# A change to a kernel

A Trainium2 kernel in raw Bass. Each change is traced through the code before it is run; then its result is given, and at the end why.

## The inputs

From the reference program:

~~~python
D_MODEL = 1024
BATCH = 1
SEQ = 256
DEPTH = 1
GRID_W = 64
CTX_LEN = 256
EPS = 1e-6
DN_HEADS = 4
DN_DK = 128
DN_DV = 128
DN_KEY = DN_HEADS * DN_DK
DN_VAL = DN_HEADS * DN_DV
DN_CONV = 3
CHUNK = 64
SC_WIDTH = 512
SC_CONV = 3
FN_GROUPS = 4
FN_GROUP_DIM = 128
FN_WIDTH = FN_GROUPS * FN_GROUP_DIM
N_BRANCH = 3
D_FF = ((8 * D_MODEL // 3 + 255) // 256) * 256
IN_SIZES = (2 * DN_KEY + DN_VAL, DN_VAL, 4 * DN_HEADS, 3 * SC_WIDTH, FN_WIDTH)
N_IN = 2 * DN_KEY + DN_VAL + DN_VAL + 4 * DN_HEADS + 3 * SC_WIDTH + FN_WIDTH
DEPTH_2 = 2
HEAD_DIM = 64
ROPE_BASE = 10000.0
CHUNK_2 = 128
D_RET = D_MODEL // 2
D_MLSTM = D_MODEL // 2
H_RET = D_RET // HEAD_DIM
H_MLSTM = D_MLSTM // HEAD_DIM
CONV_W = 3
AB_IN = 4 * D_RET + 4 * D_MLSTM + 4 * H_MLSTM
AB_SPLITS = tuple(int(s) for s in np.cumsum([D_RET] * 4 + [D_MLSTM] * 4))
H_ATTN = D_MODEL // HEAD_DIM
H_KV = 4
GQA_G = H_ATTN // H_KV
WINDOW = 128
BLK = 128
ATTN_IN = D_MODEL + 2 * H_KV * HEAD_DIM
def setup_inputs(seed=0):
    out = dict(first_inputs(seed))
    for name, value in second_inputs(seed + 1).items():
        if name != "x":
            out[name + "_2"] = value
    return out
def setup_inputs(seed=0):
    import zlib
    import numpy as np
    out = dict(_drawn_inputs(seed))
    spreads = {}
    factors = {'ctx': 12.032,
     'c_ctx': 20.693,
     'norm1_g': 6.198,
     'dn_a_log': 2.978,
     'dn_onorm_g': 35.307,
     'b_gate': 8.0,
     'norm2_g': 8.0,
     'final_g': 2.683,
     'norm_w_2': 5.555,
     'ret_norm_w_2': 8.0,
     'mlstm_conv_b_2': 64.0,
     'mlstm_norm_w_2': 46.26,
     'attn_q_norm_w_2': 21.458,
     'attn_k_norm_w_2': 8.0,
     'attn_sink_2': 8.0}
    for name, (base, spread) in spreads.items():
        noise = np.random.default_rng([zlib.crc32(name.encode()), seed]).standard_normal(out[name].shape)
        drawn = base * np.exp(spread * noise) if base else spread * noise
        out[name] = jnp.asarray(drawn.astype(out[name].dtype))
    for name, factor in factors.items():
        out[name] = (out[name] * factor).astype(out[name].dtype)
    return out
~~~

## The kernel

This version passes the check below. Parts that the changes do not touch are left out, as marked.

~~~python
import numpy as np
import concourse.bass as bass
import concourse.mybir as mybir
F32 = mybir.dt.float32
F32R = mybir.dt.float32r
ALU = mybir.AluOpType
ACT = mybir.ActivationFunctionType
AX = mybir.AxisListType
P = 128
D = 1024
KD = D // P
L = 256
T = 2 * L
CH = 128
NC = T // CH
# ... lines 16 to 22 left out
GROUPS = ((0, 8), (8, 8), (16, 6))
MODS = 3 * 24
MODS_FIRST = 9
# ... lines 26 to 31 stand in the diff
                  ("sconv", 12), ("onorm", 1), ("alog", 1), ("dtb", 1), ("eps", 1), ("eps64", 1), ("lgp", 8), ("lgb", 16),
                  ("mconv", 24), ("mcb", 8), ("gateb", 1), ("gatef", 1), ("retn", 4), ("mn", 4), ("qnw", 1), ("knw", 1),
                  ("sink", 16), ("poscol", 2), ("pick", 2), ("unused", 1)):
# ... lines 35 to 43 left out
CALL, NCALL = _columns((("ident", P), ("mean_d", P), ("ones", P), ("mean_128", P), ("mean_64", P), ("big_f", P),
                        ("big_b", P)))
C1, NC1 = _columns((("lev_f", (LV - 1) * 64), ("lev_b", (LV - 1) * 64), ("id64", 64), ("dft_ch", 2 * P), ("dft_tok", 4 * L)))
# ... lines 47 to 53 stand in the diff
ALL_POOL = ("z", "scc", "sx", "sb", "fn", "mg", "mv", "mo")
def make_plan():
    tile, chunks, entries, entry_of, fences = {}, [], [], {}, []
    def add(*key):
        tile[key] = len(tile)
# ... lines 59 to 97 left out
    def mod(count=1):
        for _ in range(count):
            n = mods[0]
            if n < MODS:
                chunk("mod", n)
                direct([("modrow", n)])
            if 0 < n <= MODS:
                add("modcol", n - 1)
            mods[0] += 1
# ... lines 107 to 154 left out
    for b, (gate, y) in enumerate((("g1", "ysc"), ("g2", "yfn"))):
# ... lines 156 to 158 left out
            split("w_gate", 4 * b + j, [(gate, 2 * j), (gate, 2 * j + 1)])
        for j in range(2):
# ... lines 161 to 198 stand in the diff
    add("oss", 1)
    use([("g0", 5)])
    add("osp", 0)
    add("osp", 1)
    split("w_gate", 11, [("g0", 6), ("g0", 7)])
# ... lines 204 to 264 left out
    def front(s):
        two = (2 * s, 2 * s + 1)
# ... lines 267 to 350 left out
def build(nc, dram, out):
# ... lines 352 to 355 left out
    def sb(name, shape, at=None, dt=F32):
        n = int(np.prod(shape[1:]))
        start = words[0] if at is None else at
        assert start + n <= limit, (name, start + n, limit)
        if at is None:
            words[0] += n
        return nc.alloc_sbuf_tensor_at(name, list(shape), dt, offset=base + 4 * start)
# ... lines 363 to 368 left out
    phase_at = words[0]
# ... lines 370 to 376 left out
    tiny = sb("tiny", [P, 320])
# ... lines 378 to 389 left out
    arena = words[0]
    def S(name):
        a, b = SMALL[name]
        return small[:, a:b]
# ... lines 394 to 403 left out
    qk = sb("qk", [P, 8, T], arena)
# ... lines 405 to 408 left out
    a2 = arena + 12288
# ... lines 410 to 415 left out
    fch = sb("fch", [P, 2, 4, 2, P], a2)
    fy = sb("fy", [P, 4, L], a2 + 6696)
    sgate = sb("sgate", [P, KD, L], a2 + 2600)
    rows = sb("rows", [P, 4, T], arena + 8192)
    sqr = sb("sqr", [P, 2, T], arena + 10240)
# ... lines 421 to 435 stand in the diff
    ogate = sqh[:, :, 0:L]
    zsave = sb("zsave", [P, 4, L], h_at - 4096)
# ... lines 438 to 520 left out
    def sem(name):
        if name not in named:
            named[name] = nc.alloc_semaphore(name)
        return named[name]
    def full(eng, *key):
        eng.wait_ge(psum_full, tile[key] + 1)
    def evacuated(eng, *key):
        eng.wait_ge(bank_free[tile[key] % BANKS], tile[key] // BANKS + 1)
    def bank(*key):
        return ps[:, tile[key] % BANKS, :]
    def free(ins, *key):
        ins.then_inc(bank_free[tile[key] % BANKS], 1)
# ... lines 533 to 555 left out
    def chunk_of(s):
        return (s, (1, 0, 3, 2)[s])
    def vbf(i):
        return B["vb"][:, i].rearrange("p a b -> p (a b)")
    def softplus_act(act, link, name, r, midway=None):
        act.wait_ge(sem(name + "_x"), 1)
        link(nc.scalar.activation(r[:, 1, :], r[:, 0, :], ACT.Abs))
        nc.scalar.activation(r[:, 1, :], r[:, 1, :], ACT.Exp, scale=-1.0).then_inc(sem(name + "_e"), 1)
# ... lines 564 to 568 left out
        V = nc.vector
# ... lines 570 to 579 left out
    def scan_dve(dve, src, dst, op, start, done):
        V = nc.vector
        for d in range(2):
            rr = slice(32 * d, 32 * d + 32)
            turn = 1 if d == 0 else -1
            for c in range(NC):
                tk = slice(CH * c, CH * c + CH)
# ... lines 587 to 605 left out
    def _(sp):
# ... lines 607 to 610 left out
        for n, ch in enumerate(chunks):
# ... lines 612 to 617 left out
            src = dram[ch["name"]][ch["i"]]
            sp.dma_start(raw[n % RAW][:, 0:src.shape[1]], src).then_inc(landed[n % RAW], 16)
# ... lines 620 to 632 left out
    def _(pool):
        link = linker(pool, "pool", pool_own)
        def lo(e):
            if entries[e]["by"]:
                pool.wait_ge(hi_ready, e + 1)
                nc.gpsimd.tensor_tensor(wl[e % SPLIT][:, 0:entries[e]["words"]], part(e),
                                        wh[e % SPLIT][:, 0:entries[e]["words"]].bitcast(F32),
                                        ALU.subtract).then_inc(lo_ready[1], 1)
# ... lines 641 to 716 left out
    def _(pe):
# ... lines 718 to 720 left out
        def begin(*key):
            t = tile[key]
            assert t == nexts[0], (key, t, nexts[0])
            nexts[0] += 1
            if t >= BANKS:
                pe.wait_ge(bank_free[t % BANKS], t // BANKS)
            return ps[:, t % BANKS, :]
        def close(ins):
            ins.then_inc(psum_full, 1)
# ... lines 730 to 737 left out
        def dense(key, xh, xl, nk, cols, before=None):
# ... lines 739 to 749 left out
        def by_token(what, half):
# ... lines 751 to 754 left out
            for c in range(NC):
                b = begin(what, half, c)
                tk = slice(CH * c, CH * c + CH)
# ... lines 758 to 797 left out
        def mod(count=1):
            for _ in range(count):
                mod_one()
        def square_sum(name, k, src=sqh):
# ... lines 802 to 823 left out
        def group_sums(key, w, src, groups=range(4)):
# ... lines 825 to 835 left out
        def group_spread(key, src, heads=1):
            b = begin(*key)
            for g in range(4):
                rows = (slice(0, P),) if heads == 1 else HALF
                for e, h in enumerate(rows):
                    r = 32 * g + 16 * e
                    ins = nc.tensor.matmul(b[h, P * g:P * g + P], ident[:, r:r + 1].to_broadcast([P, h.stop - h.start]),
                                           src, start=True, stop=True)
# ... lines 844 to 852 left out
        def behind(name, m, src=sqh):
# ... lines 854 to 875 left out
        def ffn(nm, norm_name, halves, early=None, after=None):
            cols = slice(T - L * halves, T)
            xh, xl = lambda k: h_hi[:, k, cols], lambda k: h_lo[:, k, cols]
            for g, (k0, nk) in enumerate(GROUPS):
# ... lines 880 to 893 left out
                for m in range(KD):
                    dense(("fo" + nm, KD * g + m), lambda k: gh[:, k, cols], lambda k: gl[:, k, cols], nk, cols,
                          (lambda k: pe.wait_ge(sem("g_split" + nm), k0 + k + 1)) if m == 0 else None)
# ... lines 897 to 934 left out
                ins = nc.tensor.matmul(b[:, 256 * t:256 * t + 256], fnT[:, g, P * t:P * t + P], K1("dft_ch"),
                                       start=True, stop=True)
# ... lines 937 to 958 left out
        for br, (gate, y, src) in enumerate((("g1", "ysc", scy), ("g2", "yfn", fy))):
# ... lines 960 to 962 left out
            for m in range(KD):
                if m % 4 == 0:
# ... lines 965 to 978 stand in the diff
                for i in hh:
                    r = 32 * d + i
# ... lines 981 to 993 stand in the diff
                    for hf, h in enumerate(HALF):
# ... lines 995 to 1001 stand in the diff
                    if lv == 1:
                        evacuated(pe, "X0T", n)
                    else:
                        evacuated(pe, "ZT", n, lv - 1)
                    b = begin("Y", n, lv)
# ... lines 1007 to 1011 left out
                for n in two:
# ... lines 1013 to 1023 left out
                    b = begin("Z", n, lv)
                    for i in hh:
                        for h in HALF:
                            ins = nc.tensor.matmul(b[h, 64 * i:64 * i + 64], Yc[h, n % 2, i, :],
                                                   Tmc[h, n % 2, i, :], start=True, stop=True)
                    close(ins)
                for n in two:
                    if lat and lv == 1:
                        tk = slice(CH * cs[n % 2], CH * cs[n % 2] + CH)
                        b = begin("KQ", n)
                        for i in hh:
# ... lines 1035 to 1040 stand in the diff
            for i in hh:
                for d, b in enumerate(bs):
                    near, far = HALF[d], HALF[1 - d]
                    ins = nc.tensor.matmul(b[near, 64 * i:64 * i + 64], B["A"][far, d, i, near],
# ... lines 1045 to 1050 stand in the diff
            bs = [begin("ZT", n, LV - 1) for n in two]
            for i in hh:
                for d, b in enumerate(bs):
                    near = HALF[d]
                    ins = nc.tensor.matmul(b[near, 64 * i:64 * i + 64], Tmc[near, d, i, :], Yc[near, d, i, :],
                                           start=True, stop=True)
# ... lines 1057 to 1102 stand in the diff
            group_sums(("oss", i), CA("mean_128")[:, 0:32], vbf(i))
        for m in range(5, KD):
            hdense(("g0", m), LAT)
# ... lines 1106 to 1128 left out
        for what, src, x in (("rswq", "rq", lq), ("rswk", "rk", lk)):
# ... lines 1130 to 1146 left out
        def scores(what, key, c):
            b = [begin(what, key, e) for e in range(2)]
            tk = slice(CH * c, CH * c + CH)
# ... lines 1150 to 1222 left out
        def rows_of(s):
            cc = chunk_of(s)
            lines = [slice(32 * d, 32 * d + 32) for d in range(2)]
            tk = [slice(CH * c, CH * c + CH) for c in cc]
# ... lines 1227 to 1388 left out
    def _(act):
        link = linker(act, "act", act_own)
        A = nc.scalar.activation
        eps = S("eps")
        modn = [0]
        def hi(e):
# ... lines 1395 to 1399 left out
            A(wh[e % SPLIT][:, 0:x["words"]], part(e), ACT.Copy).then_inc(hi_ready, 1)
        ahead = splitter(hi)
        def mod(count=1):
            for _ in range(count):
                n = modn[0]
                modn[0] += 1
                if n < MODS:
                    full(act, "modrow", n)
                    free(A(modrow[:, n % 2, :], bank("modrow", n)[:, 0:256], ACT.Copy), "modrow", n)
        def square(name, k, nm_res, dst=sqh):
# ... lines 1410 to 1420 left out
        def behind(name, m, of, nm_res, dst=sqh):
# ... lines 1422 to 1425 left out
        def shift(name, nidx, nm_res):
            lay, sec = nidx // 2, 3 * (nidx % 2)
            for k in range(KD):
                act.wait_ge(sem(name + "_mul"), k + 1)
                for r, cc in nm_res:
                    v = 0 if r is res_l else 1
                    ins = A(h_hi[:, k, cc], hraw[:, k % 4, cc], ACT.Identity,
                            bias=mods[:, lay, 8 * sec + k, v:v + 1])
                ins.then_inc(sem(name + "_hi"), 1)
        def decay(d, n):
            if d + n == 0:
                act.wait_ge(sem("ctx2_in"), 32)
            if n < 8:
                A((Wd if d == 0 else Wb)[:, 4 * (n % 2) + n // 2, :], K2("dist_f" if d == 0 else "dist_b"), ACT.Exp,
                  scale=S("lgb")[:, 8 * d + n:8 * d + n + 1])
            else:
                A(QD[:, d, n - 8, :], K2("pos_f" if d == 0 else "pos_b"), ACT.Exp,
                  scale=S("lgp")[:, 2 * (n - 8) + d:2 * (n - 8) + d + 1])
        CT, LT = (res_c, slice(0, L)), (res_l, slice(L, T))
        def final_squares(k):
            A(sqh[:, k, L:T], res_l[:, k, :], ACT.Square)
            A(sqh[:, k, 0:L], res_l[:, k, :], ACT.Square, scale=S("fing")[:, k:k + 1]).then_inc(sem("b1_sq"), 1)
        def ffn(nm, halves, early=None, after=None):
            c0 = T - L * halves
            for g, (k0, nk) in enumerate(GROUPS):
# ... lines 1451 to 1454 left out
                for j in range(k0, k0 + nk + 1):
# ... lines 1456 to 1458 left out
                    if j < k0 + nk:
                        ahead("fa" + nm, j)
                        full(act, "fa" + nm, j)
                        if j >= 4:
                            act.wait_ge(sem("g_split" + nm), j - 3)
# ... lines 1464 to 1466 left out
                    if j > k0:
                        i = j - 1
                        evacuated(act, "fb" + nm, i)
                        A(gh[:, i - k0, c0:T], sil[:, i % 4, c0:T], ACT.Copy).then_inc(sem("g_hi" + nm), 1)
# ... lines 1471 to 1483 left out
        A(S("cvec"), S("cvec"), ACT.Silu).then_inc(sem("cst_ready"), 1)
# ... lines 1485 to 1491 left out
        for m in range(13):
            if m < 12:
# ... lines 1494 to 1500 left out
                lat = bank("qkv", m)[:, 0:L] if only else bank("qkv", m)[:, L:T]
                free(A(cb[:, m % 3, L + 2:L + 2 + 4 * (GRID + 1)].rearrange("p (r w) -> p r w", r=4)[:, :, 0:GRID],
                       lat.rearrange("p (r w) -> p r w", r=4), ACT.Copy), "qkv", m)
            if m >= 1:
                i = m - 1
                dst = qk[:, i, :] if i < 8 else vT[:, i - 8, :]
# ... lines 1507 to 1516 left out
        A(rows[0:64, 0, :], bank("ba", 0)[0:64, :], ACT.Identity, bias=S("dtb")[0:64, :]).then_inc(sem("dsp_x"), 1)
# ... lines 1518 to 1522 left out
        for what in ("z", "scc", "sx", "sb", "fn"):
            for i in range(4):
                if i % 2 and what != "z":
# ... lines 1526 to 1531 left out
                    A(sqr[:, m % 2, cc], qk[:, m, cc], ACT.Square).then_inc(sem("l2_sq"), 1)
# ... lines 1533 to 1554 left out
        A(tiny[:, 64:96].rearrange("p (c x) -> p c x", c=NC)[:, :, 4:8], GT[:, :, 32:36],
          ACT.Exp).then_inc(sem("eG"), 1)
# ... lines 1557 to 1571 left out
        for gate, off, dst in (("g1", 8, gate0), ("g2", 16, sgate)):
            for m in range(8):
                ahead(gate, m)
# ... lines 1575 to 1601 stand in the diff
                    h = HALF[d] if lv == LV - 1 else slice(0, P)
                    full(act, "Y", n, lv)
                    free(A(Yc[h, d], bank("Y", n, lv)[h, 0:256].rearrange("p (h e) -> p h e", h=4), ACT.Copy),
                         "Y", n, lv)
                if lv == 2 and s % 2 == 0:
                    ahead("g0", s, depth=2)
                if lat and lv == 1:
# ... lines 1609 to 1632 stand in the diff
            A(B["vb"][:, i].rearrange("p (h a) b -> p h (a b)", h=2), oacc[:, 2 * i:2 * i + 2, :],
              ACT.Square).then_inc(sem("o_sq"), 1)
# ... lines 1635 to 1640 stand in the diff
        ahead("wo", 0, depth=2)
        mod(2)
        for k in range(KD):
            evacuated(act, "ydn", k)
            A(mgh[:, k, :], merged[:, k, :], ACT.Copy).then_inc(sem("mg_hi"), 1)
# ... lines 1646 to 1655 left out
        A(rc[:, 64:P], bank("ss", "b1")[:, 64:P], ACT.Sqrt, bias=eps).then_inc(sem("fin_eps"), 1)
# ... lines 1657 to 1660 left out
        A(rfin[:], bank("sp", "b1")[:, L:T], ACT.Copy).then_inc(sem("fin_copied"), 1)
        mod(2)
        shift("b1", 2, (CT, LT))
        for what, dst, sc in (("rq", lq, 1.0), ("rk", lk, 0.125)):
# ... lines 1665 to 1670 left out
        A(tin2[:, 0:16], tin2[:, 16:32], ACT.Exp).then_inc(sem("decays"), 1)
# ... lines 1672 to 1707 left out
        def conv_silu(m):
            dst = lq[:, m, :] if m < 4 else lk[:, m - 4, :]
            act.wait_ge(sem("mconv_sum"), m + 1)
            A(dst.rearrange("p (r w) -> p r w", r=2),
              cy2[:, m % 2, 0:2 * (L + 1)].rearrange("p (r w) -> p r w", r=2)[:, :, 0:L], ACT.Silu,
              bias=S("mcb")[:, m:m + 1]).then_inc(sem("mconv_done"), 1)
# ... lines 1714 to 1733 left out
        A(scr[0:64, 0, :], scr[0:64, 1, :], ACT.Identity, bias=S("gatef")[0:64, :]).then_inc(sem("mlf_x"), 1)
# ... lines 1735 to 1746 left out
        def front(s):
            for d in range(2 if s > 0 else 0):
                n = 2 * s + d
                end = CH - 1 if d == 0 else 0
# ... lines 1751 to 1756 left out
            for d in range(2):
# ... lines 1758 to 1762 left out
                A(tin3[:, 8 * d:8 * d + 8], tin3[:, 16 + 8 * d:24 + 8 * d], ACT.Exp).then_inc(sem("mW"), 1)
        front(0)
        act.wait_ge(sem("NS_zero"), 1)
        for s in range(NC):
# ... lines 1767 to 1779 left out
            for d, c in enumerate(chunk_of(s)):
                n = 2 * s + d
                full(act, "MN", n)
                dst = mout[:, :, CH * c:CH * c + CH] if d == 0 else mback[c][:]
# ... lines 1784 to 1794 left out
        for k in range(KD):
            if k >= 4:
                act.wait_ge(sem("mout_ready"), k - 3)
            A(rmh[:, k, :], (rout if k < 4 else mout)[:, k % 4, :], ACT.Copy).then_inc(sem("rm_hi"), 1)
# ... lines 1799 to 1836 left out
        for u in range(16 + 2):
            if u == 1:
                mod(3)
            if u < 16:
# ... lines 1841 to 1846 left out
                A(t4[:, 6:8], t4[:, 8:10], ACT.Exp).then_inc(sem("e_ready"), 1)
# ... lines 1848 to 1854 left out
            if u >= 2:
                w_ = u - 2
                evacuated(act, "ao", w_)
                A(aoh[:, w_ // 2, P * (w_ % 2):P * (w_ % 2) + P], otmp[:, w_ % 2, :],
                  ACT.Copy).then_inc(sem("ao_hi"), 1)
# ... lines 1860 to 1867 left out
    def _(dve):
        link = linker(dve, "dve", dve_own)
        V = nc.vector
        modn = [0]
        def lo(e):
            if entries[e]["by"] == 0:
                dve.wait_ge(hi_ready, e + 1)
                V.tensor_tensor(wl[e % SPLIT][:, 0:entries[e]["words"]], part(e),
                                wh[e % SPLIT][:, 0:entries[e]["words"]].bitcast(F32),
                                ALU.subtract).then_inc(lo_ready[0], 1)
        ahead = splitter(lo)
        def mod(count=1):
            for _ in range(count):
                n = modn[0]
                modn[0] += 1
                if 0 < n <= MODS:
                    n -= 1
                    full(dve, "modcol", n)
                    lay, c = n // 24, n % 24
                    o = 48 * lay + 2 * c
                    bias = S("bmod")[:, o:o + 2].unsqueeze(2).to_broadcast([P, 2, 2])
                    parts = bank("modcol", n)[:, 0:256].rearrange("p (m j r) -> p m r j", m=2, j=4)[:, :, 0:2, :]
                    link(V.tensor_reduce(mods[:, lay, 2 * c:2 * c + 2, :], parts, AX.X, ALU.add))
                    free(V.tensor_tensor(mods[:, lay, 2 * c:2 * c + 2, :], mods[:, lay, 2 * c:2 * c + 2, :], bias,
                                         ALU.add), "modcol", n)
                    if c in (7, 19):
                        evacuated(dve, "modcol", n)
                        i = 2 * lay + (c == 19)
                        sec = 1 if c == 7 else 4
                        g = S("gain")[:, 8 * i:8 * i + 8].unsqueeze(2).to_broadcast([P, KD, 2])
                        link(V.scalar_tensor_tensor(coef[:, i], mods[:, lay, 8 * sec:8 * sec + 8, :], 1.0, g,
                                                    ALU.add, ALU.mult))
# ... lines 1900 to 1933 left out
        def ffn(nm, lay, halves, early=None):
            c0 = T - L * len(halves)
            for g, (k0, nk) in enumerate(GROUPS):
# ... lines 1937 to 1939 left out
                for j in range(k0, k0 + nk + 1):
# ... lines 1941 to 1950 left out
                    if j > k0:
                        i = j - 1
                        dve.wait_ge(sem("g_hi" + nm), i + 1)
                        V.tensor_tensor(gl[:, i - k0, c0:T], sil[:, i % 4, c0:T],
                                        gh[:, i - k0, c0:T].bitcast(F32), ALU.subtract).then_inc(sem("g_split" + nm), 1)
# ... lines 1956 to 1976 left out
        for m in range(12):
# ... lines 1978 to 1982 left out
            conv(cy[:, m % 2, at:], cb[:, m % 3, at:], S("dconv")[:, 3 * m:3 * m + 3], n).then_inc(sem("conv_sum"), 1)
# ... lines 1984 to 2033 left out
            free(V.tensor_tensor(scy[:, i, :], bank("sb", i)[:, 0:L], scy[:, i, :], ALU.mult), "sb", i)
# ... lines 2035 to 2054 left out
        for m in range(KD):
            evacuated(dve, "g2", m)
            full(dve, "yfn", m)
            link(V.tensor_tensor(sgate[:, m, :], bank("yfn", m)[:, 0:L], sgate[:, m, :], ALU.mult))
            free(V.tensor_tensor(merged[:, m, :], merged[:, m, :], sgate[:, m, :], ALU.add), "yfn", m)
        full(dve, "yfn", 7)
# ... lines 2061 to 2071 stand in the diff
                big = CA("big_f" if d == 0 else "big_b")
                evacuated(dve, "GR", n)
                V.tensor_tensor(tiny[:, 168 + 4 * d:172 + 4 * d], GRb[:, d, :, end],
# ... lines 2075 to 2081 stand in the diff
                dve.wait_ge(sem("D"), n + 1)
                full(dve, "KK", n)
# ... lines 2084 to 2090 stand in the diff
                    mask = K1("lev_f" if d == 0 else "lev_b")[h, 0:64].unsqueeze(1).to_broadcast([64, 4, 64])
                    ins = V.tensor_tensor(Xc[h, d, 0], B["A"][h, d, :, h], mask, ALU.mult)
                ins.then_inc(sem("x0_ready"), 1)
                for h in HALF:
                    ins = V.tensor_copy(Ac[h, d], B["A"][h, d, :, h])
                ins.then_inc(sem("blocks"), 1)
                dve.wait_ge(sem("x0_ready"), n + 1)
                idb = K1("id64").unsqueeze(1).to_broadcast([P, 4, 64])
                V.tensor_tensor(Tmc[:, d], idb, Xc[:, d, 0], ALU.subtract).then_inc(sem("t_init"), 1)
            for d in range(2):
                n = 2 * s + d
                full(dve, "X0T", n)
# ... lines 2103 to 2115 stand in the diff
                n, c = 2 * s + d, cs[d]
                if lat and (lv, d) == (1, 0):
                    late_decay(1)
                if lat and lv == 2:
# ... lines 2120 to 2126 stand in the diff
                if lv == 4:
                    dve.wait_ge(sem("D"), n + 1)
                    kds = tiny[:, 176 + 4 * d:180 + 4 * d].unsqueeze(2).to_broadcast([P, 4, P])
                    ins = V.tensor_tensor(B["kd"][:, d], ktok[:, c], kds, ALU.mult)
                    if not lat:
# ... lines 2132 to 2138 stand in the diff
            for lv in range(1, LV):
                if lv == 3 and s % 2 == 0:
                    ahead("g0", s, depth=2)
                for d in range(2):
# ... lines 2143 to 2149 left out
                            ins = V.tensor_tensor(B["TT"][h, d, :, h], TTc[h, d], zt[h], ALU.subtract)
                    else:
                        near, far = HALF[d], HALF[1 - d]
                        ins = V.tensor_scalar(B["TT"][near, d, :, far], zt[near], -1.0, None, ALU.mult)
                    free(ins, "ZT", n, lv)
                    if lv < LV - 1:
                        full(dve, "Z", n, lv)
                        free(V.tensor_tensor(Tmc[:, d], Tmc[:, d],
# ... lines 2158 to 2189 stand in the diff
            V.reciprocal(B["kd"][:, i, 0, :], B["kd"][:, i, 0, :]).then_inc(sem("o_inv"), 1)
        for i in range(2):
            full(dve, "osp", i)
            o = oacc[:, 2 * i:2 * i + 2, :]
            free(V.scalar_tensor_tensor(o, o, S("onorm"), bank("osp", i).rearrange("p (h t) -> p h t", h=2),
# ... lines 2195 to 2197 left out
            ahead("g0", 6 + i, depth=1)
        ahead("wo", 0, depth=2)
# ... lines 2200 to 2206 stand in the diff
            V.tensor_tensor(mgl[:, m, :], merged[:, m, :], mgh[:, m, :].bitcast(F32),
                            ALU.subtract).then_inc(sem("mg_split"), 1)
# ... lines 2209 to 2267 left out
        for s in range(NC):
# ... lines 2269 to 2272 left out
            for what, d in jobs:
                c = cc[d]
                full(dve, what, s)
                dst = rout[:, :, CH * c:CH * c + CH]
                src = bank(what, s).rearrange("p (t e) -> p t e", t=4)
# ... lines 2278 to 2342 left out
        for s in range(NC):
            for d, c in enumerate(chunk_of(s)):
                rr = slice(32 * d, 32 * d + 32)
                tk = slice(CH * c, CH * c + CH)
                end = CH * c + (CH - 1 if d == 0 else 0)
# ... lines 2348 to 2372 left out
        def weights(s):
            for g in range(2):
                for d, c in enumerate(chunk_of(s)):
                    n = 2 * s + d
                    end = CH - 1 if d == 0 else 0
                    big = CA("big_b" if d == 0 else "big_f")
# ... lines 2379 to 2444 left out
        for k in range(KD):
# ... lines 2446 to 2448 left out
            V.tensor_tensor(rml[:, k, :], (rout if k < 4 else mout)[:, k % 4, :], rmh[:, k, :].bitcast(F32),
                            ALU.subtract).then_inc(sem("rm_split"), 1)
# ... lines 2451 to 2569 left out
    for lv in range(LV - 1):
# ... lines 2571 to 2696 left out
    for nm, w1, w2 in (("0", a["w_ffn_in"][0], a["w_ffn_out"][0]), ("1", a["ffn_w_in_2"][0], a["ffn_w_out_2"][0]),
                       ("2", a["ffn_w_in_2"][1], a["ffn_w_out_2"][1])):
# ... lines 2699 to 2702 left out
def kernel(**inputs):
# ... lines 2704 to 2707 left out
    for name, a in layout({k: np.asarray(v) for k, v in inputs.items()}).items():
        a = np.ascontiguousarray(a)
        arrays["in_" + name] = a
        dram[name] = nc.dram_tensor("in_" + name, a.shape, mybir.dt.from_np(a.dtype), kind="ExternalInput").ap()
# ... lines 2712 to 2716 left out
~~~

## The check

Each version is built for the chip and then run in the instruction-level simulator with its race detector on. The run must end, and the outputs must be finite and agree with the reference within bounds. A version can fail by a data race, a semaphore race, a deadlock, NaN or inf, wrong values, a read of memory that it has not written, or a refusal by the build. The simulator fills memory that was never written with NaN and refuses most reads of bytes that still belong to an earlier tile.

## Change 1, to the kernel above

~~~diff
--- before.py
+++ after.py
@@ -26,6 +26,7 @@
 EPS = 1e-6
 BIG = 1e30
 LV = 7
+MOD_LEVELS = (1, 3, 5)
 SMALL = {}
 _n = 0
 for _name, _w in (("cvec", 32), ("bmod", 144), ("gain", 48), ("fing", 8), ("bgate", 24), ("dconv", 36),
@@ -47,7 +48,7 @@
 C2, NC2 = _columns((("rope_c", L), ("rope_s", L), ("swap", P), ("dist_f", P), ("dist_b", P),
                     ("keep_f", P), ("keep_b", P), ("pos_f", P), ("pos_b", P), ("pair", 4 * P), ("pairx", 4 * P), ("hot", 40)))
 def sprinkled(nm, j):
-    return {"1": (2, 4, 8, 10, 14, 18, 20), "2": (2,)}.get(nm, ()).count(j)
+    return {"1": (4, 10, 18), "2": (2,)}.get(nm, ()).count(j)
 RETENTION_NORM = ((), (("rss", 0),), (("rss", 1), ("rsp", 0), ("rss", 2)), (("rsp", 1), ("rss", 3), ("rsp", 2)))
 MLSTM_NORM = ((("mss", 0), ("mss", 1), ("msp", 0)),
               (("mss", 2), ("msp", 1), ("mss", 3), ("msp", 2), ("msp", 3)))
@@ -161,38 +162,49 @@
             chunk("w_scfn", 2 * b + j)
             direct([(y, 4 * j + i) for i in range(4)])
     fence()
-    for s in range(NC):
-        two = (2 * s, 2 * s + 1)
+    for s in range(NC + 1):
+        two, past = (2 * s, 2 * s + 1), (2 * s - 2, 2 * s - 1)
+        if s < NC:
+            for n in two:
+                add("GR", n)
+            for n in two:
+                add("KK", n)
+        if s == 0:
+            mod(4)
+        else:
+            for n in past:
+                add("W", n)
+            for n in past:
+                add("V", n)
+            for n in past:
+                if s > 2:
+                    add("O", n)
+        if s == NC:
+            continue
         for n in two:
-            add("GR", n)
-            add("KK", n)
-        for n in two:
-            mod(2 - n % 2)
             add("X0T", n)
-        mod()
+        for n in past:
+            if s > 0:
+                add("U", n)
         if s % 2 == 0:
             load("w_gate", 8 + s // 2, [("g0", s), ("g0", s + 1)])
-        for lv in range(1, LV):
+        for lv in range(1, LV - 1):
             for n in two:
                 add("Y", n, lv)
             for n in two:
                 add("ZT", n, lv)
-                if lv < LV - 1:
-                    add("Z", n, lv)
+                add("Z", n, lv)
             for n in two:
                 if s >= 2 and lv == 1:
                     add("KQ", n)
+            if lv in MOD_LEVELS:
+                mod()
+        for n in two:
+            add("Y", n, LV - 1)
+        mod()
+        for n in two:
+            add("ZT", n, LV - 1)
         use([("g0", s)])
-        for n in two:
-            add("W", n)
-        for n in two:
-            add("V", n)
-        for n in two:
-            if s >= 2:
-                add("O", n)
-        for n in two:
-            if s < 3:
-                add("U", n)
     split("w_gate", 10, [("g0", 4)])
     entry(KD * P, [("g0", 5)])
     add("oss", 0)
@@ -421,15 +433,16 @@
     l2c = sb("l2c", [P, 2, P], arena + 11264)
     DB = ("A", "Tm", "TT", "X", "Y", "vb", "kd")
     B = {name: sb("d_" + name, [P, 2, 4, CH], a2 + 1024 * i) for i, name in enumerate(DB)}
-    B["E"] = sb("d_E", [P, 2, 4, CH], arena + 8192)
+    E2 = (sb("d_E", [P, 2, 4, CH], arena + 8192), qk[:, 4:8, 0:L].rearrange("p i (d c) -> p d i c", d=2))
     B["aT"] = sb("d_aT", [P, 2, 4, CH], spare)
-    B["wT"] = B["A"]
-    Xc = sb("d_Xc", [P, 2, 2, 4, 64], a2 + 1024 * DB.index("X"))
+    B["wT"] = B["X"]
+    B["new"] = B["vb"]
+    Xc = sb("d_Xc", [P, 2, 2, 4, 64], phase_at + C1["dft_ch"][0])
     Tmc = sb("d_Tmc", [P, 2, 4, 64], a2 + 1024 * DB.index("Tm"))
     TTc = sb("d_TTc", [P, 2, 4, 64], a2 + 1024 * DB.index("Tm") + 512)
     Yc = sb("d_Yc", [P, 2, 4, 64], a2 + 1024 * DB.index("Y"))
     Ac = sb("d_Ac", [P, 2, 4, 64], a2 + 1024 * DB.index("Y") + 512)
-    B["qg"] = B["E"]
+    eGl = lambda s, d: tiny[:, (160, 184)[s % 2] + 4 * d:(164, 188)[s % 2] + 4 * d]
     oacc = sb("oacc", [P, 4, L], a2 + 7168)
     GRb = sb("GRb", [P, 2, 4, CH], arena + 9216)
     St = sb("St", [P, 2, 4, P], a2 + 8192)
@@ -965,14 +978,11 @@
                     w = slot("w_scfn", 2 * br + m // 4)
                 o = P * (m % 4)
                 plain((y, m), lambda k: w[:, 512 * k + o:512 * k + o + P], lambda k: src[:, k, :], 4, L)
-        for s in range(NC):
-            two = (2 * s, 2 * s + 1)
-            lat = s >= 2
+        hh = range(4)
+        def before_blocks(s):
             cs = chunk_of(s)
-            hh = range(4)
-            for n in two:
-                d, c = n % 2, cs[n % 2]
-                tk = slice(CH * c, CH * c + CH)
+            for d in range(2):
+                n, tk = 2 * s + d, slice(CH * cs[d], CH * cs[d] + CH)
                 if n == 0:
                     evacuated(pe, "gt", 0)
                 b = begin("GR", n)
@@ -981,13 +991,64 @@
                     ins = nc.tensor.matmul(b[:, P * i:P * i + P], ident[:, r:r + 1].to_broadcast([P, P]), RM[:, tk],
                                            start=True, stop=True)
                 close(ins)
+            for d in range(2):
+                n, tk = 2 * s + d, slice(CH * cs[d], CH * cs[d] + CH)
                 b = begin("KK", n)
                 for i in hh:
                     ins = nc.tensor.matmul(b[:, P * i:P * i + P], qk[:, i, tk], qk[:, i, tk],
                                            start=True, stop=True)
                 close(ins)
+        def new_values(s):
+            for n in (2 * s, 2 * s + 1):
+                pe.wait_ge(sem("kbg_ready"), n + 1)
+                evacuated(pe, "ZT", n, LV - 1)
+                b = begin("W", n)
+                for i in hh:
+                    ins = nc.tensor.matmul(b[:, P * i:P * i + P], B["X"][:, n % 2, i, :], B["TT"][:, n % 2, i, :],
+                                           start=True, stop=True)
+                close(ins)
+            for n in (2 * s, 2 * s + 1):
+                evacuated(pe, "W", n)
+                pe.wait_ge(sem("ops_ready"), n + 1)
+                if s == 0:
+                    pe.wait_ge(sem("S_zero"), 1)
+                else:
+                    evacuated(pe, "U", n - 2)
+                b = begin("V", n)
+                for i in hh:
+                    nc.tensor.matmul(b[:, P * i:P * i + P], B["TT"][:, n % 2, i, :], B["vb"][:, n % 2, i, :],
+                                     start=True, stop=False)
+                    ins = nc.tensor.matmul(b[:, P * i:P * i + P], B["wT"][:, n % 2, i, :], St[:, n % 2, i, :],
+                                           start=False, stop=True)
+                close(ins)
+            if s >= 2:
+                for n in (2 * s, 2 * s + 1):
+                    evacuated(pe, "V", n)
+                    b = begin("O", n)
+                    for i in hh:
+                        nc.tensor.matmul(b[:, P * i:P * i + P], St[:, n % 2, i, :], E2[s % 2][:, n % 2, i, :],
+                                         start=True, stop=False)
+                        ins = nc.tensor.matmul(b[:, P * i:P * i + P], B["new"][:, n % 2, i, :], B["aT"][:, n % 2, i, :],
+                                               start=False, stop=True)
+                    close(ins)
+        def state_products(s):
+            for n in (2 * s, 2 * s + 1):
+                evacuated(pe, "V", n)
+                b = begin("U", n)
+                for i in hh:
+                    ins = nc.tensor.matmul(b[:, P * i:P * i + P], B["kd"][:, n % 2, i, :], B["new"][:, n % 2, i, :],
+                                           start=True, stop=True)
+                close(ins)
+        for s in range(NC):
+            two = (2 * s, 2 * s + 1)
+            lat = s >= 2
+            cs = chunk_of(s)
+            before_blocks(s)
+            if s == 0:
+                mod(4)
+            else:
+                new_values(s - 1)
             for n in two:
-                mod(2 - n % 2)
                 pe.wait_ge(sem("x0_ready"), n + 1)
                 b = begin("X0T", n)
                 for i in hh:
@@ -995,7 +1056,8 @@
                         ins = nc.tensor.matmul(b[h, 64 * i:64 * i + 64], Xc[h, n % 2, 0, i, :],
                                                ident[h, 64 * hf:64 * hf + 64], start=True, stop=True)
                 close(ins)
-            mod()
+            if s > 0:
+                state_products(s - 1)
             for lv in range(1, LV - 1):
                 for n in two:
                     pe.wait_ge(sem("x_level"), 10 * s + 2 * (lv - 1) + n % 2 + 1)
@@ -1035,6 +1097,8 @@
                             ins = nc.tensor.matmul(b[:, P * i:P * i + P], qk[:, i, tk], qk[:, 4 + i, tk],
                                                    start=True, stop=True)
                         close(ins)
+                if lv in MOD_LEVELS:
+                    mod()
             for n in two:
                 evacuated(pe, "ZT", n, LV - 2)
             bs = [begin("Y", n, LV - 1) for n in two]
@@ -1045,6 +1109,7 @@
                                            B["TT"][far, d, i, far], start=True, stop=True)
                     if i == 3:
                         close(ins)
+            mod()
             for n in two:
                 evacuated(pe, "Y", n, LV - 1)
                 evacuated(pe, "Z", n, LV - 2)
@@ -1057,46 +1122,7 @@
                     if i == 3:
                         close(ins)
             hdense(("g0", s), LAT)
-            for n in two:
-                pe.wait_ge(sem("kbg_ready"), n + 1)
-                evacuated(pe, "ZT", n, LV - 1)
-                b = begin("W", n)
-                for i in hh:
-                    ins = nc.tensor.matmul(b[:, P * i:P * i + P], B["X"][:, n % 2, i, :], B["TT"][:, n % 2, i, :],
-                                           start=True, stop=True)
-                close(ins)
-            for n in two:
-                evacuated(pe, "W", n)
-                pe.wait_ge(sem("ops_ready"), n + 1)
-                if s == 0:
-                    pe.wait_ge(sem("S_zero"), 1)
-                else:
-                    evacuated(pe, "U", n - 2)
-                b = begin("V", n)
-                for i in hh:
-                    nc.tensor.matmul(b[:, P * i:P * i + P], B["TT"][:, n % 2, i, :], B["vb"][:, n % 2, i, :],
-                                     start=True, stop=False)
-                    ins = nc.tensor.matmul(b[:, P * i:P * i + P], B["wT"][:, n % 2, i, :], St[:, n % 2, i, :],
-                                           start=False, stop=True)
-                close(ins)
-            if lat:
-                for n in two:
-                    evacuated(pe, "V", n)
-                    b = begin("O", n)
-                    for i in hh:
-                        nc.tensor.matmul(b[:, P * i:P * i + P], St[:, n % 2, i, :], B["qg"][:, n % 2, i, :],
-                                         start=True, stop=False)
-                        ins = nc.tensor.matmul(b[:, P * i:P * i + P], B["Y"][:, n % 2, i, :], B["aT"][:, n % 2, i, :],
-                                               start=False, stop=True)
-                    close(ins)
-            if s < 3:
-                for n in two:
-                    evacuated(pe, "V", n)
-                    b = begin("U", n)
-                    for i in hh:
-                        ins = nc.tensor.matmul(b[:, P * i:P * i + P], B["kd"][:, n % 2, i, :], B["Y"][:, n % 2, i, :],
-                                               start=True, stop=True)
-                    close(ins)
+        new_values(NC - 1)
         hdense(("g0", 4), LAT)
         for i in range(2):
             pe.wait_ge(sem("o_sq"), i + 1)
@@ -1575,27 +1601,41 @@
                 full(act, gate, m)
                 free(A(dst[:, m, :], bank(gate, m)[:, 0:L], ACT.Sigmoid, bias=S("bgate")[:, off + m:off + m + 1]),
                      gate, m)
-        def open_gate(m):
+        def open_gate(m, how=ACT.Sigmoid):
             full(act, "g0", m)
-            free(A(ogate[:, m, :], bank("g0", m)[:, 0:L], ACT.Sigmoid, bias=S("bgate")[:, m:m + 1]), "g0", m)
+            free(A(ogate[:, m, :], bank("g0", m)[:, 0:L], how, bias=S("bgate")[:, m:m + 1]), "g0", m)
+        def decay_exp(s, d):
+            n = 2 * s + d
+            act.wait_ge(sem("E1"), n + 1)
+            A(tiny[:, 176 + 4 * d:180 + 4 * d], tiny[:, 168 + 4 * d:172 + 4 * d], ACT.Exp)
+            A(E2[s % 2][:, d], E2[s % 2][:, d], ACT.Exp, scale=-1.0).then_inc(sem("D"), 1)
+        def weights_out(n):
+            full(act, "W", n)
+            free(A(B["wT"][:, n % 2], bank("W", n).rearrange("p (h e) -> p h e", h=4), ACT.Copy, scale=-1.0), "W", n)
+        def values_out(n):
+            full(act, "V", n)
+            free(A(B["new"][:, n % 2], bank("V", n).rearrange("p (h e) -> p h e", h=4), ACT.Copy), "V", n)
+        evacuated(act, "yfn", 7)
         for s in range(NC):
-            cs = chunk_of(s)
             lat = s >= 2
             for d in range(2):
                 n = 2 * s + d
                 end = CH - 1 if d == 0 else 0
-                if s == 0:
-                    evacuated(act, "yfn", 7)
-                else:
-                    evacuated(act, "U", 2 * s - 1)
                 full(act, "GR", n)
                 free(A(GRb[:, d], bank("GR", n).rearrange("p (h e) -> p h e", h=4), ACT.Copy), "GR", n)
                 evacuated(act, "GR", n)
-                A(tiny[:, 160 + 4 * d:164 + 4 * d], GRb[:, d, :, end], ACT.Exp).then_inc(sem("eGl"), 1)
-                act.wait_ge(sem("E1"), n + 1)
-                A(tiny[:, 176 + 4 * d:180 + 4 * d], tiny[:, 168 + 4 * d:172 + 4 * d], ACT.Exp)
-                A(B["E"][:, d], B["E"][:, d], ACT.Exp, scale=-1.0).then_inc(sem("D"), 1)
-            mod(4)
+                if s >= 2:
+                    evacuated(act, "U", n - 4)
+                A(eGl(s, d), GRb[:, d, :, end], ACT.Exp).then_inc(sem("eGl"), 1)
+            for d in range(2):
+                decay_exp(s, d)
+                if s > 0:
+                    weights_out(2 * s - 2 + d)
+            if s == 0:
+                mod(4)
+            else:
+                for d in range(2):
+                    values_out(2 * s - 2 + d)
             for lv in range(1, LV):
                 for d in range(2):
                     n = 2 * s + d
@@ -1609,24 +1649,21 @@
                     for d in range(2):
                         n = 2 * s + d
                         act.wait_ge(sem("E2"), n - 3)
-                        A(B["E"][:, d], B["E"][:, d], ACT.Exp, scale=-1.0).then_inc(sem("DT"), 1)
+                        A(E2[s % 2][:, d], E2[s % 2][:, d], ACT.Exp, scale=-1.0).then_inc(sem("DT"), 1)
                 if lat and lv == 2:
                     for d in range(2):
                         n = 2 * s + d
                         evacuated(act, "KQ", n)
-                        A(B["E"][:, d], GRb[:, d], ACT.Exp).then_inc(sem("eGR"), 1)
-            for d in range(2):
-                n = 2 * s + d
-                full(act, "W", n)
-                free(A(B["wT"][:, d], bank("W", n).rearrange("p (h e) -> p h e", h=4), ACT.Copy, scale=-1.0),
-                     "W", n)
-            open_gate(s)
+                        A(E2[s % 2][:, d], GRb[:, d], ACT.Exp).then_inc(sem("eGR"), 1)
+                if lv in MOD_LEVELS or lv == LV - 1:
+                    mod()
+            open_gate(s, ACT.Identity)
             if s == 3:
                 ahead("g0", 4)
-            for d in range(2):
-                n = 2 * s + d
-                full(act, "V", n)
-                free(A(B["Y"][:, d], bank("V", n).rearrange("p (h e) -> p h e", h=4), ACT.Copy), "V", n)
+        for n in (6, 7):
+            weights_out(n)
+        for n in (6, 7):
+            values_out(n)
         for i in range(2):
             if i == 0:
                 evacuated(act, "O", 7)
@@ -1635,6 +1672,7 @@
         for i in range(2):
             full(act, "oss", i)
             free(A(B["kd"][:, i, 0, :], bank("oss", i)[:, 0:P], ACT.Sqrt, bias=eps), "oss", i)
+        A(ogate[:, 0:4, :], ogate[:, 0:4, :], ACT.Sigmoid)
         for m in range(4, KD):
             ahead("g0", m)
             open_gate(m)
@@ -2061,11 +2099,32 @@
         V.memset(B["TT"][:], 0.0)
         V.memset(St[:], 0.0).then_inc(sem("S_zero"), 1)
         dve.wait_ge(sem("S_zero"), 1)
+        def outputs_and_state(s):
+            if s >= 2:
+                for d in range(2):
+                    n, c = 2 * s + d, chunk_of(s)[d] - 2
+                    full(dve, "O", n)
+                    dst = oacc[:, :, CH * c:CH * c + CH]
+                    src = bank("O", n).rearrange("p (h e) -> p h e", h=4)
+                    if s == 2:
+                        free(V.tensor_copy(dst, src), "O", n)
+                    else:
+                        if d == 0:
+                            evacuated(dve, "O", 5)
+                        free(V.tensor_tensor(dst, dst, src, ALU.add), "O", n)
+            if s < 3:
+                for d in range(2):
+                    n = 2 * s + d
+                    dve.wait_ge(sem("eGl"), n + 1)
+                    full(dve, "U", n)
+                    for i in range(4):
+                        ins = V.scalar_tensor_tensor(St[:, d, i], St[:, d, i], eGl(s, d)[:, i:i + 1],
+                                                     bank("U", n)[:, P * i:P * i + P], ALU.mult, ALU.add)
+                    free(ins, "U", n)
         for s in range(NC):
             cs = chunk_of(s)
             lat = s >= 2
-            if s > 0:
-                full(dve, "U", 2 * s - 1)
+            E = E2[s % 2]
             for d in range(2):
                 n, c = 2 * s + d, cs[d]
                 end = CH - 1 if d == 0 else 0
@@ -2075,7 +2134,7 @@
                                 GT[:, c, 32 * d:32 * d + 4], ALU.subtract)
                 for i in range(4):
                     g = GT[:, c, 32 * d + i:32 * d + i + 1]
-                    ins = V.scalar_tensor_tensor(B["E"][:, d, i], GRb[:, d, i], g, big, ALU.subtract, ALU.max)
+                    ins = V.scalar_tensor_tensor(E[:, d, i], GRb[:, d, i], g, big, ALU.subtract, ALU.max)
                 ins.then_inc(sem("E1"), 1)
             for d in range(2):
                 n, c = 2 * s + d, cs[d]
@@ -2084,7 +2143,7 @@
                 for i in range(4):
                     be = GT[:, c, 64 + 4 * d + i:65 + 4 * d + i]
                     ins = V.scalar_tensor_tensor(B["A"][:, d, i], bank("KK", n)[:, P * i:P * i + P], be,
-                                                 B["E"][:, d, i], ALU.mult, ALU.mult)
+                                                 E[:, d, i], ALU.mult, ALU.mult)
                 free(ins, "KK", n)
                 evacuated(dve, "KK", n)
                 for h in HALF:
@@ -2103,13 +2162,16 @@
                 idb = K1("id64").unsqueeze(1).to_broadcast([P, 4, 64])
                 free(V.tensor_tensor(TTc[:, d], idb, bank("X0T", n)[:, 0:256].rearrange("p (h e) -> p h e", h=4),
                                      ALU.subtract), "X0T", n)
-            mod(4)
+            if s == 0:
+                mod(4)
+            else:
+                outputs_and_state(s - 1)
             def late_decay(d):
                 n, c = 2 * s + d, cs[d]
                 big = CA("big_b" if d == 0 else "big_f")
                 for i in range(4):
                     g = GT[:, c, 32 * d + i:32 * d + i + 1]
-                    ins = V.scalar_tensor_tensor(B["E"][:, d, i], GRb[:, d, i], g, big, ALU.subtract, ALU.max,
+                    ins = V.scalar_tensor_tensor(E[:, d, i], GRb[:, d, i], g, big, ALU.subtract, ALU.max,
                                                  reverse0=True)
                 ins.then_inc(sem("E2"), 1)
             def beside(lv, d):
@@ -2120,7 +2182,7 @@
                     dve.wait_ge(sem("DT"), n - 3)
                     full(dve, "KQ", n)
                     free(V.tensor_tensor(B["aT"][:, d], bank("KQ", n).rearrange("p (h e) -> p h e", h=4),
-                                         B["E"][:, d], ALU.mult), "KQ", n)
+                                         E[:, d], ALU.mult), "KQ", n)
                 if lv == 3:
                     bet = GT[:, c, 64 + 4 * d:68 + 4 * d].unsqueeze(2).to_broadcast([P, 4, P])
                     V.tensor_tensor(B["vb"][:, d], vtok[:, c], bet, ALU.mult)
@@ -2132,7 +2194,7 @@
                         ins.then_inc(sem("ops_ready"), 1)
                 if lat and lv == 5:
                     dve.wait_ge(sem("eGR"), n - 3)
-                    V.tensor_tensor(B["qg"][:, d], qk[:, 4:8, CH * c:CH * c + CH], B["E"][:, d],
+                    V.tensor_tensor(E[:, d], qk[:, 4:8, CH * c:CH * c + CH], E[:, d],
                                     ALU.mult).then_inc(sem("ops_ready"), 1)
             if lat:
                 late_decay(0)
@@ -2158,32 +2220,14 @@
                                              bank("Z", n, lv)[:, 0:256].rearrange("p (h e) -> p h e", h=4),
                                              ALU.subtract), "Z", n, lv)
                     beside(lv, d)
+                if lv in MOD_LEVELS or lv == LV - 1:
+                    mod()
             for d in range(2):
                 n, c = 2 * s + d, cs[d]
                 full(dve, "Y", n, LV - 1)
                 bx = tiny[:, 96 + 8 * c + 4 * d:100 + 8 * c + 4 * d].unsqueeze(2).to_broadcast([P, 4, P])
                 V.tensor_tensor(B["X"][:, d], ktok[:, c], bx, ALU.mult).then_inc(sem("kbg_ready"), 1)
-            if lat:
-                for d in range(2):
-                    n, c = 2 * s + d, cs[d] - 2
-                    full(dve, "O", n)
-                    dst = oacc[:, :, CH * c:CH * c + CH]
-                    src = bank("O", n).rearrange("p (h e) -> p h e", h=4)
-                    if s == 2:
-                        free(V.tensor_copy(dst, src), "O", n)
-                    else:
-                        if d == 0:
-                            evacuated(dve, "O", 5)
-                        free(V.tensor_tensor(dst, dst, src, ALU.add), "O", n)
-            if s < 3:
-                for d in range(2):
-                    n = 2 * s + d
-                    dve.wait_ge(sem("eGl"), n + 1)
-                    full(dve, "U", n)
-                    for i in range(4):
-                        ins = V.scalar_tensor_tensor(St[:, d, i], St[:, d, i], tiny[:, 160 + 4 * d + i:161 + 4 * d + i],
-                                                     bank("U", n)[:, P * i:P * i + P], ALU.mult, ALU.add)
-                    free(ins, "U", n)
+        outputs_and_state(NC - 1)
         ahead("g0", 5)
         for i in range(2):
             evacuated(dve, "oss", i)
@@ -2200,7 +2244,7 @@
         mod(2)
         for m in range(KD):
             full(dve, "ydn", m)
-            evacuated(dve, "g0", m)
+            evacuated(dve, "g0", max(m, 4))
             link(V.tensor_tensor(ogate[:, m, :], bank("ydn", m)[:, 0:L], ogate[:, m, :], ALU.mult))
             free(V.tensor_tensor(merged[:, m, :], merged[:, m, :], ogate[:, m, :], ALU.add), "ydn", m)
             dve.wait_ge(sem("mg_hi"), m + 1)
~~~

### Trace

1. The diff in order:
 - `MOD_LEVELS = (1, 3, 5)`; `sprinkled("1")` goes from seven entries to three.
 - Plan: both GR then both KK; at s=0 `mod(4)` before the X0T pair; for s>0 W, V, O, U of the preceding step; mods after levels 1, 3, 5 and after the last Y.
 - Buffers: `E2` (d_E, and q columns 0:L), `wT` on X, `new` on vb, `Xc` on the dft constants, `eGl` at tiny 160 or 184.
 - PE: `before_blocks`, `new_values`, `state_products` in the plan's order.
 - ACT: split helpers, gates 0 to 3 held as Identity, one later Sigmoid, moved mods.
 - DVE: `outputs_and_state(s - 1)` after X0T, `mod(4)` there at s=0, per-level mods; gate wait `max(m, 4)`.

2. Count of mods. Old: 4 per step, 16, plus 7 sprinkled = 23. New: 4 + 4·4 = 20, plus 3 = 23. PE, ACT and DVE each run `mod(4)` at s=0 and one after levels 1, 3, 5 and 6. The counts agree.

3. `Xc` at `C1["dft_ch"][0]`: the columns before it are 384 + 384 + 64 = 832. Xc takes 2·2·4·64 = 1024 words, so 832 to 1856, inside the dft columns (832 to 2112). Their last readers are PE products that precede yfn. DVE has `full(dve, "yfn", 7)` and the Trainium skill says that matmuls complete in program order, so the first write is ordered. The SP wait that admits the later constants is left out; no fault is shown there.

4. `E2`. Even steps use d_E, odd steps q columns 0:256. KQ runs only for s ≥ 2, where `chunk_of` gives chunks 2 and 3, columns 256 to 511, so columns 0:256 have no reader among KQ. The multiply into qg reads L:T and writes 0:L: disjoint. Is qg of step 2 overwritten before O(4), O(5)? Step 3 writes E2[1], so no.

5. `wT` on X: ACT writes X[:, d] after `full(act, "W", n)`, so the W read is over; DVE writes X again at the end of the next step, after `full(dve, "U", n)`, and U follows V on PE. `new` on vb: ACT writes after `full(act, "V", n)`; DVE rewrites vb at level 3 of the next step, after O and U were full. At the tail the Square into vb waits on `evacuated(act, "O", 7)`. These close.

6. Removed waits on U at the head of the step. GRb is rewritten by ACT: the late_decay reads of step 2 are covered by `act.wait_ge(sem("E2"), n - 3)`, the earlier ones by E1. tiny 176:184 is rewritten after E1 of step s, which DVE issues after the kd multiply of step s-1 on its in-order queue. eGl uses two places, and ACT waits `evacuated(act, "U", n - 4)` before reusing one. Other users of tiny 184:192 would be in left-out lines.

7. Gates: Sigmoid in place on `ogate[:, 0:4, :]` reads what ACT itself wrote. Between them stand `full(act, "V", 6)`, and V(6) waits for the W(6) evacuation issued on ACT after `open_gate(3)`. ScalarE is strict FIFO, so this is ordered. DVE waits for g0 4, issued after the Sigmoid.

8. PSUM banks at s=0. `begin` has `pe.wait_ge(bank_free[t % BANKS], t // BANKS)`: tile t waits until tile t - BANKS is freed. The KK tile holds 4·128 = 512 fp32, one bank, and the Trainium skill gives 8 banks, so BANKS is at most 8; take 8. Let b be the tile of GR 0. In the plan: GR b, b+1; KK b+2, b+3; `mod(4)` gives modrow and modcol alternately, b+4 to b+11 (modrow has a tile key, since ACT does `full(act, "modrow", n)`); X0T 0 is b+12 and X0T 1 is b+13. With 9 first mods and 72 in all, each of these four makes both tiles.

9. The frees, by tile:
 - b+8, b+9 reuse GR, freed by ACT.
 - b+10, b+11 reuse KK, freed by DVE after D.
 - b+12 (X0T 0) reuses b+4, a modrow, freed by ACT in its `mod(4)`, which follows only the GR copies and the decay exponentials.
 - b+13 (X0T 1) reuses b+5, a modcol. Only DVE frees a modcol, by `free(..., "modcol", n)` inside its `mod`.

10. Question: does DVE reach its `mod(4)` before X0T 1 is full? Its order is the loop `for d in range(2)` with `full(dve, "X0T", n)` and the TTc subtraction, for n=0 and n=1, and only then `if s == 0: mod(4)`. At n=1 it waits for psum_full to reach tile b+13 + 1. PE cannot begin b+13 until bank (b+5) % 8 is freed, which is DVE's next work. PE waits on DVE and DVE on PE.

11. Can another count satisfy either wait? `bank_free` is per bank and counts one per tile; the tile in that bank before b+13 is b+5, so t // 8 needs exactly its free. psum_full counts PE closes in tile order, and PE stands at b+13. No. The mods moved into the levels come later and cannot help.

12. Comparison with the replaced order: GR and KK b to b+3, two mods b+4 to b+7, X0T 0 at b+8 (over GR), one mod b+9, b+10, X0T 1 at b+11 (over a KK tile), last mod b+12, b+13. There neither X0T stood eight behind a modcol. The new order lost that spacing. With fewer banks, say 7, X0T 0 at b+12 would itself stand behind the modcol b+5.

13. Step s ≥ 1 for completeness: GR, KK, W, V from b to b+7; V at b+7 reuses the g0 tile, freed by `open_gate(s - 1)`; X0T at b+8 or b+10 reuses GR or KK, freed before DVE waits on X0T. No cycle there.

14. Weighing: the traced data hazards of the moved buffers close on the printed waits. The cycle at s=0 between PE's `begin("X0T", 1)` and DVE's `full(dve, "X0T", 1)` arises on every schedule, since both queues are in order, and comes in the first trip. Forecast: the run stops with PE and DVE waiting on each other.

Verdict before the run: it deadlocks (chance of passing: 4 in 100).

### Result

The version deadlocked.

~~~text
DeadlockException: Deadlock detected!
simulate(): machine quiescent with 64 timeline(s) still parked — deadlock:
  core 0 I-15519: parked on SemWait { wait: SyncWait { sync_type: semaphore, id: 100, ant_name: Some("psum_full"), wait_mode: sem_ge_imm, wait_value: Some(144), wait_reg: None }, receive_overhead_ns: 8 }
  core 0 I-18110: parked on SemWait { wait: SyncWait { sync_type: semaphore, id: 100, ant_name: Some("psum_full"), wait_mode: sem_ge_imm, wait_value: Some(143), wait_reg: None }, receive_overhead_ns: 7 }
[cut]
~~~

## Trying a fix

Steps 8 to 11 hold: `psum_full` 143 is DVE's X0T 1, 144 ACT's next Y; PE's line is cut. DVE's `mod(4)` must precede X0T. The level-1 mod sets a second cycle: at steps 2 and 3, Z 1 of level 2 needs KQ 1's bank, freed later by `beside(2, 1)`.

~~~diff
--- before.py
+++ after.py
@@ -27,5 +27,5 @@
 BIG = 1e30
 LV = 7
-MOD_LEVELS = (1, 3, 5)
+MOD_LEVELS = (2, 3, 5)
 SMALL = {}
 _n = 0
@@ -2157,4 +2157,6 @@
                 idb = K1("id64").unsqueeze(1).to_broadcast([P, 4, 64])
                 V.tensor_tensor(Tmc[:, d], idb, Xc[:, d, 0], ALU.subtract).then_inc(sem("t_init"), 1)
+            if s == 0:
+                mod(4)
             for d in range(2):
                 n = 2 * s + d
@@ -2163,7 +2165,5 @@
                 free(V.tensor_tensor(TTc[:, d], idb, bank("X0T", n)[:, 0:256].rearrange("p (h e) -> p h e", h=4),
                                      ALU.subtract), "X0T", n)
-            if s == 0:
-                mod(4)
-            else:
+            if s > 0:
                 outputs_and_state(s - 1)
             def late_decay(d):
~~~

DVE now frees the four modcols before waiting on X0T. From the first Y of level 1, KQ 1 is tile 7; without a mod at level 1, Z 1 of level 2 is tile 13, reusing tile 5. The level-2 mod reuses both KQ banks, freed by then. The total stays 20 plus 3. A left-out wait, such as the one admitting later constants over `Xc`, or another user of `tiny` 184:192, remains the risk. Chance of passing: 80 in 100.

The patched version passed the check.

The run confirms that the three hunks together pass, not on a chip. No run tested the `MOD_LEVELS` hunk alone, so the second cycle rests on the tile count and on `BANKS` being 8, whose line is left out. The patch cures. It gives up the level-1 place of one mod and, at s=0, X0T subtraction ahead of DVE's mods. "must precede X0T" is too strong: placing `mod(4)` after X0T in the plan and in PE would also break that cycle; ACT takes no X0T tile and could stay as it is.

## Why change 1 failed

A tile may begin in `begin` once the tile `BANKS` places earlier is freed, so the freeing must not come after a wait for the new tile. Before the change the X0T tiles reused a GR and a KK bank, both freed ahead of DVE's wait, and level 1 had no mod.

A chip would hang as well: these are semaphore waits in the code, and the Trainium skill's hang page lists unsatisfiable semaphore waits as a cause.

The trace in hindsight. The forecast was right, and steps 8 to 11 decided it.

Step 13's "No cycle there" is true of the X0T tiles it counts, but the trace missed a second cycle at s=2, which no run met by itself. With the mod at level 1, Y is c, c+1; ZT and Z c+2 to c+5; KQ c+6, c+7; mod c+8, c+9. At level 2, Z of the second chunk is c+15, over KQ 1 at c+7. DVE frees that KQ in `beside(lv, d)`, after `full(dve, "Z", n, lv)` for that very Z. Steps 3 and 6 name left-out lines.

To carry over. When PSUM tiles are reordered in a rotation of `BANKS`, find for each tile the one `BANKS` places earlier, and check that its free does not wait, directly or through another engine, for the new tile or a later one; repeat this for every kind of step, including level 1 into level 2 where KQ exists.
